# A change to a kernel

A Trainium2 kernel in raw Bass. Each change is traced through the code before it is run; then its result is given, and at the end why.

## The inputs

From the reference program:

~~~python
D_MODEL = 1024
BATCH = 1
SEQ = 1024
DEPTH = 1
DEC_BATCH = 1
DEC_SEQ = 32
PAST_LEN = 128
CHUNK = 64
D_POOL = 512
N_POOL_GROUPS = 4
POOL_GROUP = D_POOL // N_POOL_GROUPS
POOL_WINDOWS = (2, 4, 8, 16)
POOL_HIST = max(POOL_WINDOWS) - 1
D_CONV = 512
CONV_WIDTH = 31
CONV_HIST = CONV_WIDTH - 1
N_EXPERT_GROUPS = 4
EXPERTS_PER_GROUP = 8
TOP_K_INNER = 2
D_EXPERT = 256
IN_COLS = D_POOL + 2 * D_CONV + 2 * D_MODEL
RMS_EPS = 1e-6
LN_EPS = 1e-5
kernel_name = "gated_pool_conformer_hiermoe_stream"
_drawn_inputs = setup_inputs
def setup_inputs(seed: int = 0) -> dict:
    key = jax.random.key(seed)
    ks = jax.random.split(key, 24)
    n = lambda k, s, sc: jax.random.normal(k, s, jnp.float32) * sc
    G, E, F = N_EXPERT_GROUPS, EXPERTS_PER_GROUP, D_EXPERT
    return {
        'x_prompt': n(ks[0], (BATCH, SEQ, D_MODEL), 1.0),
        'x_sample': n(ks[1], (DEC_BATCH, DEC_SEQ, D_MODEL), 1.0),
        'state_pool': n(ks[2], (DEPTH, DEC_BATCH, POOL_HIST, D_POOL), 1.0),
        'state_conv': n(ks[3], (DEPTH, DEC_BATCH, CONV_HIST, D_CONV), 0.5),
        'g_mix': 1.0 + n(ks[4], (DEPTH, D_MODEL), 0.05),
        'w_in': n(ks[5], (DEPTH, D_MODEL, IN_COLS), D_MODEL ** -0.5),
        'w_pool_grp': n(ks[6], (DEPTH, N_POOL_GROUPS, POOL_GROUP, POOL_GROUP), POOL_GROUP ** -0.5),
        'pool_scale': 1.0 + n(ks[7], (DEPTH, D_POOL), 0.1),
        'w_pool_out': n(ks[8], (DEPTH, D_POOL, D_MODEL), D_POOL ** -0.5),
        'w_dw': n(ks[9], (DEPTH, CONV_WIDTH, D_CONV), CONV_WIDTH ** -0.5),
        'b_dw': n(ks[10], (DEPTH, D_CONV), 0.02),
        'ln_g': 1.0 + n(ks[11], (DEPTH, D_CONV), 0.05),
        'ln_b': n(ks[12], (DEPTH, D_CONV), 0.02),
        'w_conv_out': n(ks[13], (DEPTH, D_CONV, D_MODEL), D_CONV ** -0.5),
        'w_out': n(ks[14], (DEPTH, D_MODEL, D_MODEL), D_MODEL ** -0.5),
        'g_ffn': 1.0 + n(ks[15], (DEPTH, D_MODEL), 0.05),
        'w_rg': n(ks[16], (DEPTH, D_MODEL, G), D_MODEL ** -0.5),
        'b_rg': n(ks[17], (DEPTH, G), 0.01),
        'w_re': n(ks[18], (DEPTH, D_MODEL, G * E), D_MODEL ** -0.5),
        'b_re': n(ks[19], (DEPTH, G * E), 0.01),
        'w_gate': n(ks[20], (DEPTH, G, E, D_MODEL, F), D_MODEL ** -0.5),
        'w_up': n(ks[21], (DEPTH, G, E, D_MODEL, F), D_MODEL ** -0.5),
        'w_down': n(ks[22], (DEPTH, G, E, F, D_MODEL), F ** -0.5),
        'g_final': 1.0 + n(ks[23], (D_MODEL,), 0.05),
    }
def setup_inputs(seed=0):
    import zlib
    import numpy as np
    out = dict(_drawn_inputs(seed))
    spreads = {}
    factors = {'ln_b': 4.574, 'b_re': 3.455, 'b_rg': 5.94}
    for name, (base, spread) in spreads.items():
        noise = np.random.default_rng([zlib.crc32(name.encode()), seed]).standard_normal(out[name].shape)
        drawn = base * np.exp(spread * noise) if base else spread * noise
        out[name] = __import__('jax').numpy.asarray(drawn.astype(out[name].dtype))
    for name, factor in factors.items():
        out[name] = (out[name] * factor).astype(out[name].dtype)
    return out
~~~

## The kernel

This version passes the check below. Parts that the changes do not touch are left out, as marked.

~~~python
from contextlib import ExitStack
import concourse.bass as bass
from concourse import mybir
ACT = mybir.ActivationFunctionType
ALU = mybir.AluOpType
AX = mybir.AxisListType
F32 = mybir.dt.float32
F32R = mybir.dt.float32r
BF16 = mybir.dt.bfloat16
U32 = mybir.dt.uint32
I32 = mybir.dt.int32
P = 128
D = 1024
KD = D // P
# ... lines 15 to 17 left out
T = SEQ + DEC
# ... lines 19 to 21 left out
CH = T // 3
CHUNKS = 3
D_POOL = 512
D_CONV = 512
GR = D_POOL // P
PH = 15
CW = 31
HIST = CW - 1
UW = PH + SEQ + PH + DEC
VW = HIST + SEQ + HIST + DEC
CWID = SEQ + HIST + DEC
G = 4
E = 8
GE = G * E
F = 256
KF = F // P
NR = G + GE
CAP = 104
# ... lines 40 to 47 stand in the diff
EARLY = 6
BATCHES = ((0, EARLY), (EARLY, TILES))
WIDE = max(b - a for a, b in BATCHES)
RMS_EPS = 1e-6
LN_EPS = 1e-5
def build(nc, I, O):
    with ExitStack() as ctx:
        def sem(name):
            return ctx.enter_context(nc.semaphore(name))
        cursor = [16512]
        def region(nbytes):
            o = cursor[0]
            cursor[0] += (nbytes + 31) // 32 * 32
            assert cursor[0] <= 229344, cursor
            return o
        def at(name, shape, dt, offset):
            return nc.alloc_sbuf_tensor_at(name, shape, dt, offset=offset)
        def small(name, shape, dt=F32):
# ... lines 66 to 73 left out
        r_yp = region(2 * GR * T * 4)
        r_w = region(6 * KD * P * 4)
        r_s = region(2 * T * 4)
# ... lines 77 to 86 left out
        xs = at("xs", [P, XS, D], F32, r_yp)
        xn = at("xn", [P, XN, D], F32, r_yp + XS * D * 4)
        g_mix_b = at("g_mix_b", [P, D], F32, r_yp + (XS + XN) * D * 4)
        squares = at("squares", [P, D], F32, r_s)
        first_root = at("first_root", [P, 1], F32, r_s + 2 * D * 4)
        r_x = r_m + 30304
        W_AT = [(r_w + s * 4096, r_w + 12288 + s * 4096) for s in range(3)] + [(r_x, r_s + 4096)]
        w_raw = [at(f"w_raw{s}", [P, KD, P], F32, a) for s, (a, b) in enumerate(W_AT)]
        w_lo = [at(f"w_lo{s}", [P, KD, P], F32R, a) for s, (a, b) in enumerate(W_AT)]
        w_hi = [at(f"w_hi{s}", [P, KD, P], F32R, b) for s, (a, b) in enumerate(W_AT)]
# ... lines 97 to 103 left out
        assert 2 * UW * 4 <= 8704 and r_win + 8704 + T * 4 <= r_x
        d_hi = at("d_hi", [P, GR, T], F32R, r_yp)
        d_lo = at("d_lo", [P, GR, T], F32R, r_yp + GR * T * 4)
        y_hi = at("y_hi", [P, GR, T], F32R, r_yp)
        y_lo = at("y_lo", [P, GR, T], F32R, r_yp + GR * T * 4)
# ... lines 109 to 112 left out
        S = at("S", [P, 2, T], F32, r_s)
# ... lines 114 to 116 left out
        ln_pairs = at("ln_pairs", [P, 2, 2, LN_W], F32, r_s)
        ln_total = at("ln_total", [P, 2, LN_W], F32, r_s + 16 * LN_W)
        assert 24 * LN_W <= 2 * T * 4
        xr = at("xr", [P, 2, 512], F32, r_s)
        WO_AT = [[r_yp + q * 2 * T * 4 for q in range(4)], [r_uv + q * 8192 for q in range(4)]]
        wo_raw = [[at(f"wo_raw{h}{q}", [P, 2, 512], F32, o) for q, o in enumerate(WO_AT[h])] for h in range(2)]
        wo_lo = [[at(f"wo_lo{h}{q}", [P, 2, 512], F32R, o) for q, o in enumerate(WO_AT[h])] for h in range(2)]
        wo_hi = [[at(f"wo_hi{h}{q}", [P, 2, 512], F32R, o + 4096) for q, o in enumerate(WO_AT[h])] for h in range(2)]
        Gc = [at(f"Gc{j}", [P, T], F32, r_yp + (2 + j) * T * 4) for j in range(6)] + [S[:, 0, :], S[:, 1, :]]
# ... lines 126 to 136 left out
        h2 = at("h2", [P, 2, D], F32, r_w)
        h2T = at("h2T", [P, 2, KD, P], F32, r_w + 8192)
        g_ffn_b = at("g_ffn_b", [P, D], F32, r_w + 16384)
        w_r = at("w_r", [P, KD, NR], F32, r_w + 20480)
        b_r = at("b_r", [P, NR], F32, r_w + 21632)
        L = at("L", [P, TILES, NR], F32, r_w + 21792)
        squares2 = at("squares2", [P, D], F32, r_s + 4096)
# ... lines 144 to 168 left out
        assert cur[0] <= r_wo + 4096
        N9 = [P, TILES]
        nmax = const("nmax", [P, 1], start=r_s + 8192)
        np_f = const("np_f", [P, 1])
        swap = const("swap", N9)
        assert cur[0] <= r_s + 8448
        tg = const("tg", [P, WIDE, G], start=r_w + 23104)
        gm = const("gm", [P, WIDE])
        best = const("best", [P, TILES, E])
        at_best = const("at_best", [P, TILES, E], U32)
        pair = const("pair", [P, 2, WIDE])
        g_col = const("g_col", [P, KD])
        assert cur[0] <= r_w + 24576
        Ek = const("Ek", [P, 2, TILES, GE], start=r_yp + 28320)
        A = const("A", [P, TILES, GE], BF16)
        tmp = const("tmp", [P, 2, WIDE, GE])
        assert cur[0] <= r_yp + 32768
        slot_f = const("slot_f", [P, CAP], start=r_yp + 32768)
        rank = const("rank", [P, 2, TILES])
        gmax = const("gmax", N9)
        dg = const("dg", [P, TILES, G])
        zsum = const("zsum", N9)
        ex = const("ex", N9)
        den = const("den", N9)
        ge8 = const("ge8", [P, PASSES - 1])
        assert cur[0] <= r_yp + 33792
        slot_rows = const("slot_rows", [P, 2, TILES, 2, GE], BF16, start=r_uv + 32768)
        assert cur[0] <= r_yp
        w_off = [r_yp, r_h, r_h + 24576, r_uv]
        wgu = [at(f"wgu{u}", [P, 2, KD, F], F32, w_off[u]) for u in range(WB)]
# ... lines 199 to 210 stand in the diff
        act_out = at("act_out", [P, F], F32, r_w + 1024)
        AT_hi = at("AT_hi", [P, KF, P], F32R, r_w + 2048)
        AT_lo = at("AT_lo", [P, KF, P], F32R, r_w + 3072)
        end_AT = [at("end_AT_hi", [P, KF, P], F32R, r_h + 57344), at("end_AT_lo", [P, KF, P], F32R, r_h + 58368)]
        wdn_hi = [at("wdn_hi0", [P, D], F32R, r_w + 20480), at("wdn_hi1", [P, D], F32R, r_w + 12288)]
        end_hi = [at(f"end_hi{c}", [P, D], F32R, r_h + 49152 + c * 4096) for c in range(KF)]
        wdn_lo = [at(f"wdn_lo{u}", [P, KF, D], F32R, w_off[u] + 16384) for u in range(WB)]
        FIRST_AT = [r_yp + t * 4096 for t in range(4)] + [r_h + t * 4096 for t in range(4)] + [r_yp + 16384]
        SECOND_AT = [r_uv + t * 4096 for t in range(TILES - 1)] + [r_w + 4096]
        yy = [[at(f"yy{k}{t}", [P, D], F32, (FIRST_AT, SECOND_AT)[k][t]) for t in range(TILES)] for k in range(2)]
        wts = const("wts", [P, TILES, 2], start=r_h + 65536)
        g_idx = const("g_idx", [P, GE])
        wrap = const("wrap", [P, GE])
        found = const("found", [P, GE])
        s_idx = const("s_idx", [P, GE])
        g_now = const("g_now", [P, 4], U32)
        s_now = const("s_now", [P, WB], U32)
        np_i = const("np_i", [P, 2], I32)
        share = const("share", [P, TILES, 2])
        assert cur[0] <= r_m
        g_fin_b = at("g_fin_b", [P, D], F32, r_h + 61440)
        sq3 = at("sq3", [P, 2, D], F32, r_s)
        half_sums = at("half_sums", [P, 2], F32, r_s + 8192)
# ... lines 234 to 237 left out
        ps = ctx.enter_context(nc.psum_tensor("ps", [P, 8, 512], F32))
# ... lines 239 to 269 left out
        s_tail = sem("s_tail")
# ... lines 271 to 324 left out
        s_tx = sem("s_tx")
        s_xtA = sem("s_xtA")
        s_xtD = sem("s_xtD")
# ... lines 328 to 331 left out
        s_dnhi = sem("s_dnhi")
        s_dnlo = sem("s_dnlo")
        s_down = sem("s_down")
        s_yA = sem("s_yA")
        s_yD = sem("s_yD")
# ... lines 337 to 355 left out
        s_ys = [sem(f"s_ys{u}") for u in range(WB)]
# ... lines 357 to 363 left out
        def wait(eng, s, v):
            if not isinstance(v, int) or v > 0:
                eng.wait_ge(s, v)
# ... lines 367 to 388 left out
        def first(it):
            return isinstance(it, int) and it == 0
        def last(i, u):
            return isinstance(i, int) and i == GE // WB - 1 and u == WB - 1
        def ending(i, u):
            return isinstance(i, int) and i == GE // WB - 1 and u >= WB - 2
# ... lines 395 to 418 left out
        AT_PANEL = {p: m for m, p in enumerate(PANELS)}
# ... lines 420 to 428 left out
        EV_A = {p: i + 1 for i, p in enumerate(ev_A)}
        EV_D = {p: i + 1 for i, p in enumerate(ev_D)}
# ... lines 431 to 452 left out
        LAST_CO = NPAN - 1
        w_po_v = I["w_pool_out"][0].rearrange("(k p) m -> p k m", p=P)
        w_co_v = I["w_conv_out"][0].rearrange("(k p) m -> p k m", p=P)
        w_out_v = I["w_out"][0].rearrange("(k p) m -> p k m", p=P)
        M_TILES = [(0, 2), (2, 5), (5, TILES - 1)]
        def by_tile(j, a, b):
            return M[:, j, a * P:b * P].rearrange("p (t c) -> p t c", c=P)
        def m_ready(t):
            return KD - 1 + next(c + 1 for c in range(CHUNKS) if t < M_TILES[c][1] or c == CHUNKS - 1)
        TAIL = [8, 1, 3, 5, 0, 2, 4, 6, 7]
        SECOND_ORDER = [8, 1, 3, 0, 5, 2, 4, 6, 7]
        LN_PIECES = [(a, min(LN_W, CWID - a)) for a in range(0, CWID, LN_W)]
        END = TAIL[-1]
        ADDED = [t for t in TAIL[:-1] if t not in SUMMED]
        FIRST_ADDS = ADDED + [END]
        LEFT, RIGHT = slice(0, 512), slice(512, 1024)
        def total(t, n):
            return ps[:, t:t + 2, :].rearrange("p h d -> p (h d)") if t in SUMMED else x1[0:n, t, :]
# ... lines 471 to 477 stand in the diff
        RANK_BANK = (7, 3)
        FIND_BANK, FIND_AGAIN = 2, 4
        @block.sync
        def _(sp):
            def panel_load(m):
                s, K = slot_of(m), depth(m)
                if m > FIRST:
                    sp.wait_ge(s_mm, mm_count(slot_before(m), 2))
                sp.dma_start(w_raw[s][:, 0:K], panel_source(m)).then_inc(s_w[s], 16)
            def wo_load(h, q):
                sp.dma_start(wo_raw[h][q][:], w_out_v[:, 2 * q:2 * q + 2, h * 512:(h + 1) * 512]).then_inc(s_wo[h][q], 16)
            def residual_load(n):
                h, t = divmod(n, TILES)
                src, rows = x_rows(t)
                sp.dma_start(xr[0:rows, n % 2, :], src[:, h * 512:(h + 1) * 512]).then_inc(s_xr[n % 2], 16)
            for t in range(TILES):
                src, n = x_rows(t)
                if t >= XS:
# ... lines 496 to 501 left out
                if t == 5:
                    for q, v in enumerate(("b_dw", "ln_g", "ln_b", "pool_scale")):
# ... lines 504 to 548 left out
            def load(e, it, u, which, wait_used=True):
                parts = ((gate_v, wgu[u][:, 0], s_gp, PAIRS), (up_v, wgu[u][:, 1], s_gp, PAIRS), (down_v, wdn[u][:], s_down, 1))
                for n, (src, dst, s_used, each) in enumerate(parts):
                    if n not in which:
                        continue
                    if wait_used:
                        wait(sp, s_used, (it - WB + 1) * each)
                    s1 = src[e] if isinstance(e, int) else src[bass.ds(e, 1)].rearrange("a p k f -> (a p) k f")
# ... lines 557 to 559 left out
            for n in range(2 * TILES):
# ... lines 561 to 564 left out
                if h == 1 and t >= 2:
                    h2_store(t - 2)
                    for u, part in EARLY_LOADS[t]:
                        sp.wait_ge(s_o, TILES + 3 * u)
                        load(u * E, 0, u, (part,), False)
            h2_store(TILES - 2)
            load(2 * E, 0, 2, (2,), False)
            h2_store(TILES - 1)
            sp.wait_ge(s_o, 2 * TILES)
            load((WB - 1) * E, 0, WB - 1, (0, 1, 2), False)
            sp.wait_ge(s_sC, 2)
            for q, of in enumerate(("prompt", "sample")):
                sp.dma_start(O["new_conv_" + of][0, 0], ends_out[0:HIST, q, :]).then_inc(s_tail, 16)
                sp.dma_start(O["new_pool_" + of][0, 0], ends_out[HIST:HIST + PH, q, :]).then_inc(s_tail, 16)
            sp.wait_ge(s_xg[0], 16)
            for u in range(WB):
                load(u * E + 1, WB + u, u, (0, 1))
                if u > 0:
                    load((u - 1) * E + 1, WB + u - 1, u - 1, (2,))
            with sp.Fori(2, GE // WB) as i:
                for u in range(WB):
                    it = i * WB + u
                    load(u * E + i, it, u, (0, 1))
                    if u > 0:
                        load((u - 1) * E + i, it - 1, u - 1, (2,))
                    else:
                        load((WB - 1) * E + i - 1, it - 1, WB - 1, (2,))
# ... lines 592 to 595 left out
            with sp.If(n_pass > 1):
                with sp.Fori(1, n_pass) as p:
                    with sp.Fori(0, GE // WB) as i:
                        for u in range(WB):
                            load(u * E + i, p * GE + i * WB + u, u, (0, 1, 2))
# ... lines 601 to 603 left out
            for u in range(WB):
                sp.wait_ge(s_ys[u], more * (16 * (GE // WB)) + 16 * (GE // WB - 1))
            for t in range(4):
                rows_back(0, t, s_yf)
            sp.wait_ge(s_tx, n_pass * (2 * GE))
# ... lines 609 to 611 left out
            for u in range(WB):
                sp.wait_ge(s_ys[u], n_pass * (16 * (GE // WB)))
            for t in SECOND_ORDER:
                rows_back(1, t, s_yy[t])
            for i, t in enumerate(TAIL[:-1]):
                store(i, t)
            for h, cols in enumerate((LEFT, RIGHT)):
# ... lines 619 to 621 left out
            sp.wait_ge(s_tail, 64)
        @block.gpsimd
        def _(pool):
# ... lines 625 to 670 left out
            def x1_times_g(t, h):
                n = P if t < TILES - 1 else LAST
                pool.wait_ge(s_res, h * TILES + t + 1)
                cols = slice(h * 512, (h + 1) * 512)
# ... lines 675 to 706 left out
            def scatter(p, i, u):
                it = p * GE + i * WB + u
                pool.wait_ge(s_yA, it + 1)
                pool.wait_ge(s_yD, it + 1)
                pool.reg_add(s_bound, pool.zero_reg, 2 * T - 1)
                pool.indirect_dma_start(out=YK, out_offset=bass.IndirectOffsetOnAxis(ap=s_now[0:CAP, u:u + 1], axis=0),
                                        in_=Y[u][0:CAP, :], in_offset=None,
                                        bounds_check=s_bound, oob_is_err=False).then_inc(s_ys[u], 16)
# ... lines 715 to 733 left out
        def _(act):
            def h_hi_copy(t):
                n = P if t < TILES - 1 else LAST
                act.wait_ge(s_xT, t + 1)
                for q in range(2):
                    a = act.activation(h_hi[:, 4 * q:4 * q + 4, t * P:t * P + n], turned(t, q, n), ACT.Copy)
                a.then_inc(s_hhi, 1)
            def split_hi(m):
                s, K = slot_of(m), depth(m)
                act.wait_ge(s_w[s], 16 * load_count(m))
                act.activation(w_hi[s][:, 0:K], w_raw[s][:, 0:K], ACT.Copy).then_inc(s_whi, 1)
# ... lines 745 to 751 left out
            for t in range(TILES):
# ... lines 753 to 760 left out
                if t == 6:
                    act.wait_ge(s_ident, 2)
                    grow(V, 0, 0, 0, HIST, ACT.Copy)
                if t == 8:
                    grow(U, GR - 1, 2, 0, PH, ACT.Copy)
                    grow(V, 0, 0, 1, HIST, ACT.Copy)
# ... lines 767 to 777 left out
            act.activation(grp_hi[:], grp_raw[:], ACT.Copy).then_inc(s_grphi, 1)
            grow(U, GR - 1, 2, 1, PH, ACT.Copy)
            grow(V, 0, 0, 2, HIST, ACT.Sigmoid)
            grow(U, GR - 1, 2, 2, PH, ACT.Copy)
            def diff_hi(n):
                g = GR - 1 - n
                act.wait_ge(s_diff, n + 1)
                act.activation(d_hi[:, g, :], diff[:], ACT.Copy).then_inc(s_dhi, 1)
            def group_hi(i):
                g, c = GRP[i]
                act.wait_ge(s_grp, i + 1)
                act.activation(y_hi[:, g, c * CH:(c + 1) * CH], ps[:, 6 + i % 2, 0:CH], ACT.Copy,
# ... lines 790 to 793 left out
            def evict(m, c):
# ... lines 795 to 797 left out
                elif kind == "u":
                    grow(U, j, m, c, PH, ACT.Copy)
# ... lines 800 to 807 left out
            def ln_square(p):
                a, w = LN_PIECES[p]
                act.wait_ge(s_cen, p + 1)
                wait(act, s_qsum, p)
                act.activation(ln_sq[:, :, 0:w], C[:, :, a:a + w], ACT.Square).then_inc(s_csq, 1)
            def ln_root(p):
                w = LN_PIECES[p][1]
                act.wait_ge(s_var, p + 1)
                wait(act, s_norm, p)
# ... lines 817 to 826 left out
            def m_hi(j):
                act.wait_ge(s_madd, 3 * (j + 1))
                act.activation(m_parts[:, 0, j], by_tile(j, 0, TILES - 1), ACT.Copy)
                act.activation(m_parts_end[:, 0, j], M[:, j, FULL:T], ACT.Copy).then_inc(s_mhi, 1)
            def wo_split_hi(h, q):
                act.wait_ge(s_wo[h][q], 16)
                act.activation(wo_hi[h][q][:], wo_raw[h][q][:], ACT.Copy).then_inc(s_wohi, 1)
# ... lines 834 to 882 left out
            for c in range(CHUNKS):
                act.wait_ge(s_madd, 3 * (KD - 1) + c + 1)
                a, b = M_TILES[c]
                op = act.activation(m_parts[:, 0, KD - 1, a:b], by_tile(KD - 1, a, b), ACT.Copy)
                if c == CHUNKS - 1:
                    op = act.activation(m_parts_end[:, 0, KD - 1], M[:, KD - 1, FULL:T], ACT.Copy)
# ... lines 889 to 891 left out
            def h2_turned(t):
                n = P if t < TILES - 1 else LAST
                act.wait_ge(s_h2T, t + 1)
                wait(act, s_lg, t - 1)
                for q in range(2):
                    src = ps[:, 4 + q, :].rearrange("p (k t) -> p k t", k=4)[:, :, 0:n]
                    a = act.activation(h2T[:, t % 2, 4 * q:4 * q + 4, 0:n], src, ACT.Copy)
                a.then_inc(s_h2c, 1)
            def h2_scaled(t):
# ... lines 901 to 903 left out
                act.activation(h2[0:n, t % 2, :], h2[0:n, t % 2, :], ACT.Copy, scale=rstd[0:n, t:t + 1]).then_inc(s_h2e, 1)
            def rows_low(q):
                lo, hi = BATCHES[q]
                for k in range(2):
                    act.wait_ge(s_ek, 2 * q + k + 1)
                    act.activation(slot_rows[:, k, lo:hi, 1], Ek[:, k, lo:hi], ACT.Copy, scale=row_lo[:]).then_inc(s_lo, 1)
            for t in range(TILES):
# ... lines 911 to 914 left out
                wait(act, s_sq2, t)
# ... lines 916 to 924 left out
            def gate_hi(it, u, loads, j):
                act.wait_ge(s_wl[u], 32 * loads)
                wait(act, s_gp, (it - 1) * PAIRS + j + 1)
                act.activation(wgu_hi[j][:], wgu[u][:, :, PIECES[j], :], ACT.Copy).then_inc(s_gh, 1)
            act.wait_ge(s_h2st[1], 16 * (TILES // 2))
            act.wait_ge(s_lg, TILES)
            for j in range(PAIRS):
                act.wait_ge(s_wl[0], 32)
                act.activation(wgu_hi[j][:], wgu[0][:, :, PIECES[j], :], ACT.Copy).then_inc(s_gh, 1)
            rows_low(1)
            act.wait_ge(s_sT, 1)
            for q in range(2):
                op = act.activation(ends_out[:, q, :], ps[0:HIST + PH, 4 + 2 * q, :], ACT.Copy)
            op.then_inc(s_sC, 1)
            def exponentials():
                act.wait_ge(s_ra, 1)
                act.activation(dg[:], dg[:], ACT.Exp).then_inc(s_re, 1)
                act.wait_ge(s_ra, 2)
# ... lines 943 to 957 stand in the diff
                act.wait_ge(s_tact, it + 1)
                if out is AT_hi:
# ... lines 960 to 976 stand in the diff
                if last(i, u):
                    act.wait_ge(s_tx, 2 * it + 2)
                    down_hi(p, i, u, end_hi)
                act.wait_ge(s_gp, (it + 1) * PAIRS)
                wait(act, s_prod, it)
                act.activation(sg[0:CAP, :], ps[0:CAP, 2 + b, 0:F], ACT.Silu).then_inc(s_sg, 1)
                if not last(i, u):
                    x_turned(it + 1)
                    for j in range(AHEAD, PAIRS):
                        gate_hi(it + 1, (u + 1) % WB, p * (GE // WB) + i + (u + 1) // WB + 1, j)
                if last(i, u):
# ... lines 988 to 1000 stand in the diff
            def one(p):
                if not isinstance(p, int):
                    for j in range(PAIRS):
                        gate_hi(p * GE, 0, p * (GE // WB) + 1, j)
                x_turned(p * GE)
                if isinstance(p, int):
                    exponentials()
# ... lines 1008 to 1014 stand in the diff
                    for q, t in enumerate(SUMMED):
                        act.activation(w_diag[:, q, k, :], ident[:], ACT.Copy, scale=wts[:, t, k:k + 1]).then_inc(s_wd, 1)
                act.activation(end_diag[:], ident[:], ACT.Copy, scale=wts[:, END, 1:2]).then_inc(s_wd, 1)
                act.activation(sumsq[:, 0:1], eps_rms[:], ACT.Sqrt)
                for i, t in enumerate(TAIL[:-1]):
                    n = P if t < TILES - 1 else LAST
                    if t in SUMMED:
                        act.wait_ge(s_ps, SUMMED.index(t) + 1)
                    else:
                        act.wait_ge(s_fa, ADDED.index(t) + 1)
                    wait(act, s_fq, i - 1)
                    act.activation(sq3[0:n, i % 2, :], total(t, n), ACT.Square, accum_out=sumsq[0:n, t:t + 1]).then_inc(s_fq, 1)
                    act.wait_ge(s_fq, i + 1)
                    act.activation(rstd[0:n, t:t + 1], sumsq[0:n, t:t + 1], ACT.Sqrt, scale=1.0 / D,
                                   bias=eps_rms[0:n, :]).then_inc(s_fs, 1)
                act.wait_ge(s_fa, len(ADDED) + 1)
                act.activation(sq3[:, 0, LEFT], x1[:, END, LEFT], ACT.Square, accum_out=half_sums[:, 0:1]).then_inc(s_fq, 1)
                act.wait_ge(s_ps, len(SUMMED) + 1)
# ... lines 1033 to 1037 left out
        def _(dve):
# ... lines 1039 to 1178 left out
            halves = [0]
            def ln_add(src, q, w, s_done):
                dve.tensor_tensor(ln_pairs[:, q, :, 0:w], src[:, 0:2], src[:, 2:4], ALU.add).then_inc(s_half, 1)
                halves[0] += 1
                dve.wait_ge(s_half, halves[0])
                dve.tensor_tensor(ln_total[:, q, 0:w], ln_pairs[:, q, 0, 0:w], ln_pairs[:, q, 1, 0:w], ALU.add).then_inc(s_done, 1)
            def ln_mean_sum(p):
# ... lines 1186 to 1189 left out
                wait(dve, s_mean, p)
                ln_add(C[:, :, a:a + w], 0, w, s_csum)
            def ln_square_sum(p):
                w = LN_PIECES[p][1]
                dve.wait_ge(s_csq, p + 1)
                wait(dve, s_var, p)
# ... lines 1196 to 1311 left out
            def h2_tile(t):
                dve.wait_ge(s_rs2, t + 1)
                wait(dve, s_h2st[t % 2], 16 * (t // 2))
# ... lines 1315 to 1332 left out
            def choose(q):
# ... lines 1334 to 1346 left out
                chain(dve.scalar_tensor_tensor(out=only.rearrange("p t (g e) -> p t g e", g=G),
                                               in0=tgb.unsqueeze(3).to_broadcast((P, nb, G, E)), scalar=-1.0e30, in1=le,
# ... lines 1349 to 1422 left out
                dve.tensor_tensor(ex[:], best[:, :, 1], best[:, :, 0], ALU.subtract).then_inc(s_ra, 1)
                dve.wait_ge(s_cnt, 1)
                chain(dve.tensor_reduce(nmax[:], ps[:, 5, 0:GE], AX.X, ALU.max))
                chain(dve.tensor_tensor(ge8[:], nmax[:].to_broadcast((P, PASSES - 1)), thr[:], ALU.is_gt))
                chain(dve.tensor_reduce(np_f[:], ge8[:], AX.X, ALU.add))
                dve.tensor_scalar(np_i[:, 1:2], np_f[:], 0.0, None, ALU.add)
                dve.tensor_scalar(np_i[:, 0:1], np_f[:], 1.0, None, ALU.add).then_inc(s_np, 1)
                dve.wait_ge(s_re, 2)
                chain(dve.tensor_reduce(zsum[:], dg[:], AX.X, ALU.add))
                chain(dve.tensor_scalar(den[:], ex[:], 1.0, None, ALU.add))
                chain(dve.tensor_tensor(den[:], den[:], zsum[:], ALU.mult))
                dve.scalar_tensor_tensor(out=share[:, :, 0], in0=swap[:], scalar=0.5, in1=ex[:], op0=ALU.is_lt, op1=ALU.max)
                dve.tensor_tensor(share[:, :, 1], swap[:], ex[:], ALU.max)
                chain(dve.reciprocal(den[:], den[:]))
                chain(dve.tensor_tensor(wts[:], share[:], den[:].unsqueeze(2).to_broadcast((P, TILES, 2)), ALU.mult))
            def gate_lo(it, u, j):
                dve.wait_ge(s_gh, it * PAIRS + j + 1)
                dve.tensor_tensor(wgu_lo[u][:, :, PIECES[j], :], wgu[u][:, :, PIECES[j], :], wgu_hi[j][:].bitcast(F32),
# ... lines 1441 to 1452 stand in the diff
                return ap[0:rows, e:e + 1] if isinstance(e, int) else ap[0:rows, bass.ds(e, 1)]
# ... lines 1454 to 1473 stand in the diff
                it = p * GE + i * WB + u
                b = u % 2
                if not (isinstance(i, int) and i == GE // WB - 1):
                    g_column(u * E + i + 1, u)
                if last(i, u):
                    down_lo(it, u, end_hi)
                dve.wait_ge(s_sg, it + 1)
                wait(dve, s_tact, it)
                dve.tensor_tensor(act_out[0:CAP, :], sg[0:CAP, :], ps[0:CAP, 2 + b, F:2 * F], ALU.mult).then_inc(s_prod, 1)
                nu = (u + 1) % WB
                if not last(i, u):
                    x_turned(it + 1)
                    for j in range(AHEAD, PAIRS):
                        gate_lo(it + 1, nu, j)
                if last(i, u):
                    dve.wait_ge(s_tx, 2 * it)
# ... lines 1490 to 1499 stand in the diff
                    for j in range(AHEAD):
                        gate_lo(it + 2, (u + 2) % WB, j)
            def one(p):
                step_no = [0]
                def prep(op):
                    step_no[0] += 1
                    op.then_inc(s_prep, 1)
                    dve.wait_ge(s_prep, p * PREP + step_no[0])
                if not isinstance(p, int):
                    for k in range(2):
                        placed(k, 0, TILES).then_inc(s_where, 1)
                dve.wait_ge(s_rows, p + 1)
                if isinstance(p, int):
                    dve.wait_ge(s_ct, 2)
                slots = ps[0:CAP, FIND_BANK if isinstance(p, int) else FIND_AGAIN, 0:4 * GE]
                parts = slots.rearrange("p (h e) -> p e h", h=4)
                by_group = parts.rearrange("p (g e) h -> p g e h", g=G)
                offset = 0.0 if isinstance(p, int) else TOP
                if isinstance(p, int):
                    with nc.allow_low_precision(reason="row numbers are whole numbers below 4096"):
                        dve.tensor_reduce(g_now[0:CAP, 0:WB], by_group[:, :, 0, :], AX.X, ALU.add).then_inc(s_gc, WB)
                prep(dve.tensor_reduce(found[0:CAP], parts, AX.X, ALU.add))
                prep(dve.tensor_scalar(wrap[0:CAP], found[0:CAP], TOP - offset, pad_add[0:CAP, :], ALU.is_ge, ALU.mult))
                prep(dve.scalar_tensor_tensor(out=g_idx[0:CAP], in0=found[0:CAP], scalar=offset, in1=wrap[0:CAP],
                                              op0=ALU.add, op1=ALU.add))
                if not isinstance(p, int):
                    dve.tensor_copy(g_now[0:CAP, 0:WB], g_idx[0:CAP].rearrange("p (g e) -> p g e", g=G)[:, :, 0]).then_inc(s_gc, WB)
                prep(dve.tensor_scalar(s_idx[0:CAP], found[0:CAP], 2.0, 2.0 * offset, ALU.mult, ALU.add))
                prep(dve.tensor_reduce(wrap[0:CAP], slots[:, 2 * GE:4 * GE].rearrange("p (h e) -> p e h", h=2), AX.X, ALU.add))
                prep(dve.scalar_tensor_tensor(out=s_idx[0:CAP], in0=wrap[0:CAP], scalar=0.0, in1=s_idx[0:CAP],
                                              op0=ALU.is_lt, op1=ALU.add))
                prep(dve.tensor_scalar(rank[:], rank[:], -float(CAP), None, ALU.add))
                if isinstance(p, int):
                    dve.wait_ge(s_cnt, 1)
                for j in range(PAIRS):
                    gate_lo(p * GE, 0, j)
                x_turned(p * GE)
                if isinstance(p, int):
                    passes_and_weights()
# ... lines 1539 to 1545 stand in the diff
            def add_expert(t, k, cols, s_done):
                n = rows_of(t)
                dve.scalar_tensor_tensor(out=x1[0:n, t, cols], in0=yy[k][t][0:n, cols], scalar=wts[0:n, t, k:k + 1],
                                         in1=x1[0:n, t, cols], op0=ALU.mult, op1=ALU.add).then_inc(s_done, 1)
            def add_first(t):
                dve.wait_ge(s_yf, 16 * TILES)
                add_expert(t, 0, slice(0, D), s_f1)
            def add_second(t):
                dve.wait_ge(s_yy[t], 16)
                dve.wait_ge(s_f1, FIRST_ADDS.index(t) + 1)
                add_expert(t, 1, LEFT if t == END else slice(0, D), s_fa)
            def finish(t):
                i, n = TAIL.index(t), rows_of(t)
                dve.wait_ge(s_fs, i + 1)
                dve.reciprocal(rstd[0:n, t:t + 1], rstd[0:n, t:t + 1]).then_inc(s_fr, 1)
                dve.wait_ge(s_fr, i + 1)
                dve.scalar_tensor_tensor(out=x1[0:n, t, :], in0=total(t, n), scalar=rstd[0:n, t:t + 1],
                                         in1=g_fin_b[0:n, :], op0=ALU.mult, op1=ALU.mult).then_inc(s_fo, 1)
# ... lines 1564 to 1590 left out
        def _(pe):
            def product(m, c, hi, lo):
                s, K = slot_of(m), depth(m)
                for k in range(K):
                    for q, (a, r) in enumerate(((w_hi, hi), (w_hi, lo), (w_lo, hi))):
# ... lines 1596 to 1644 left out
            def grouped(i):
# ... lines 1646 to 1653 left out
                for q, (a, r) in enumerate(((grp_hi, d_hi), (grp_hi, d_lo), (grp_lo, d_hi))):
                    op = pe.matmul(ps[:, 6 + i % 2, 0:CH], a[:, g, :], r[:, g, c * CH:(c + 1) * CH], start=(q == 0), stop=(q == 2))
                op.then_inc(s_grp, 1)
            def mean(p):
                w = LN_PIECES[p][1]
                pe.wait_ge(s_csum, p + 1)
                wait(pe, s_cen, p)
                pe.matmul(ps[:, 6, 0:w], ln_mean[:], ln_total[:, 0, 0:w], start=True, stop=True).then_inc(s_mean, 1)
            def variance(p):
                w = LN_PIECES[p][1]
                pe.wait_ge(s_qsum, p + 1)
                wait(pe, s_lstd, p)
# ... lines 1666 to 1689 left out
            def h2_turn(t):
                n = P if t < TILES - 1 else LAST
                pe.wait_ge(s_res, TILES + t + 1)
                wait(pe, s_h2c, t)
# ... lines 1694 to 1697 left out
            def logits(t):
# ... lines 1699 to 1702 left out
                wait(pe, s_lrow, t)
# ... lines 1704 to 1735 left out
            def out_part(n, ks):
                h, t = divmod(n, TILES)
                for k in ks:
# ... lines 1739 to 1746 left out
                    else:
                        o = 2 * KD * FULL + k * 2 * LAST
                        both = hT[:, o:o + P]
                        terms = ((both, wo_hi), (both, wo_lo))
                    for q, (a, w) in enumerate(terms):
# ... lines 1752 to 1778 left out
            logits(TILES - 2)
            h2_turn(TILES - 1)
            ranks_before()
            logits(TILES - 1)
            find(0)
            pe.wait_ge(s_lrow, TILES)
            pe.wait_ge(s_sC, 1)
            for q in range(2):
                for g in range(GR):
                    m = pe.transpose(ps[0:HIST + PH, 4 + 2 * q, g * P:(g + 1) * P], ends[:, q, g, :], ident[:])
            m.then_inc(s_sT, 1)
            keep_running(0, 1)
            ranks(1)
            keep_running(0, 3)
            find(1).then_inc(s_rows, 1)
            for t in range(TILES):
                m = pe.matmul(ps[:, 5, 0:GE], one_b[:], A[:, t, :], start=(t == 0), stop=(t == TILES - 1))
            m.then_inc(s_cnt, 1)
# ... lines 1797 to 1803 stand in the diff
                    m = pe.transpose(ps[:, c // 4, (c % 4) * P:(c % 4) * P + r], X[0:r, u, c * P:(c + 1) * P], ident[0:r, 0:r])
                    if c % 4 == 3:
                        m.then_inc(s_tx, 1)
            def act_turn(it, u):
                pe.wait_ge(s_prod, it + 1)
                turned_in = act_out[0:CAP, :].rearrange("r (p c) -> r c p", c=KF)
                for c in range(KF):
                    m = pe.transpose(ps[:, 2 + u % 2, c * P:c * P + CAP], turned_in[:, c, :], ident[0:CAP, 0:CAP])
                m.then_inc(s_tact, 1)
            def down(it, u, halves, turned, columns=(0, 1)):
                A_hi, A_lo = turned
                b = u % 2
                pe.wait_ge(s_act, it + 1)
                wait(pe, s_yA, it - 1)
                wait(pe, s_yD, it - 1)
                pe.wait_ge(s_dnlo, it + 1)
                for h in columns:
                    cols = slice(h * 512, (h + 1) * 512)
                    for c in range(KF):
                        for q, (a, w) in enumerate(((A_hi, halves[c][:, cols]), (A_lo, halves[c][:, cols]),
                                                    (A_hi, wdn_lo[u][:, c, cols]))):
                            m = pe.matmul(ps[0:CAP, 4 + 2 * b + h, :], a[:, c, 0:CAP], w, start=(c + q == 0),
                                          stop=(c == KF - 1 and q == 2))
                if columns[-1] == 1:
                    m.then_inc(s_down, 1)
            def step(p, i, u):
                it = p * GE + i * WB + u
                b = u % 2
# ... lines 1832 to 1851 stand in the diff
                if last(i, u):
                    down(it - 1, u - 1, wdn_hi, (AT_hi, AT_lo), (0,))
                    act_turn(it, u)
                    down(it - 1, u - 1, wdn_hi, (AT_hi, AT_lo), (1,))
                else:
                    if not (isinstance(i, int) and i == 0 and u == 0):
                        down(it - 1, (u - 1) % WB, wdn_hi, (AT_hi, AT_lo))
                    act_turn(it, u)
            def one(p):
                if isinstance(p, int):
                    keep_running(0, 14)
                else:
                    wait(pe, s_yA, p * GE)
                    for k in range(2):
                        pe.wait_ge(s_where, 2 * p + 2 + k + 1)
                        for t in range(TILES):
                            m = pe.matmul(ps[0:CAP, FIND_AGAIN, 2 * k * GE:2 * (k + 1) * GE], where[:, k, t, :],
                                          slot_rows[:, k, t].rearrange("p h e -> p (h e)"),
# ... lines 1870 to 1873 left out
                n = pass_count(pe) if isinstance(p, int) else None
# ... lines 1875 to 1890 left out
            def tail(passes):
                residual(0)
                residual(2)
                pe.wait_ge(s_yA, passes * GE)
                pe.wait_ge(s_yD, passes * GE)
# ... lines 1896 to 1929 left out
~~~

## The check

Each version is built for the chip and then run in the instruction-level simulator with its race detector on. The run must end, and the outputs must be finite and agree with the reference within bounds. A version can fail by a data race, a semaphore race, a deadlock, NaN or inf, wrong values, a read of memory that it has not written, or a refusal by the build. The simulator fills memory that was never written with NaN and refuses most reads of bytes that still belong to an earlier tile.

## Change 1, to the kernel above

~~~diff
--- before.py
+++ after.py
@@ -40,8 +40,7 @@
 PASSES = (T + CAP - 1) // CAP
 TOP = 2048.0
 WB = 4
-WHOLE = 1
-PIECES = [slice(c, min(c + 2, KD)) for c in range(WHOLE, KD, 2)]
+PIECES = [slice(c, c + 2) for c in range(0, KD, 2)]
 PAIRS = len(PIECES)
 AHEAD = 2
 SUMMED = (0, 2, 4, 6)
@@ -199,12 +198,10 @@
         wdn = [at(f"wdn{u}", [P, KF, D], F32, w_off[u] + 16384) for u in range(WB)]
         X = at("X", [P, 4, D], F32, r_h + 49152)
         Y = [at(f"Y{u}", [P, D], F32, o) for u, o in enumerate((r_uv + 24576, r_uv + 28672, r_s + 4352, r_wo))]
-        XT = at("XT", [P, WHOLE, P], F32, r_yp + 24576)
-        XT_hi = at("XT_hi", [P, KD - WHOLE, P], F32R, r_yp + 24576 + WHOLE * P * 4)
-        XT_lo = at("XT_lo", [P, KD - WHOLE, P], F32R, r_yp + 24576 + KD * P * 4)
-        assert 24576 + (2 * KD - WHOLE) * P * 4 <= 32768
+        XT_hi = at("XT_hi", [P, KD, P], F32R, r_yp + 24576)
+        XT_lo = at("XT_lo", [P, KD, P], F32R, r_yp + 28672)
         wgu_lo = [at(f"wgu_lo{u}", [P, 2, KD, F], F32R, w_off[u]) for u in range(WB)]
-        wgu_hi = [at(f"wgu_hi{j}", [P, 2, 2, F], F32R, (r_w + 4096, r_w + 8192, r_s, r_w + 16384)[j])[:, :, 0:PIECES[j].stop - PIECES[j].start]
+        wgu_hi = [at(f"wgu_hi{j}", [P, 2, 2, F], F32R, (r_w + 4096, r_w + 8192, r_s, r_w + 16384)[j])
                   for j in range(PAIRS)]
         where = at("where", [P, 2, TILES, CAP], BF16, r_yp + 24576)
         sg = at("sg", [P, F], F32, r_w)
@@ -471,7 +468,7 @@
         def act_turned(u):
             return ps[:, 2 + u % 2, 0:KF * P].rearrange("p (c t) -> p c t", c=KF)[:, :, 0:CAP]
         def split_chunks(rows=P):
-            return ps[:, 0:2, :].rearrange("p b (c t) -> p (b c) t", c=4)[:, WHOLE:KD, 0:CAP]
+            return ps[:, 0:2, :].rearrange("p b (c t) -> p (b c) t", c=4)[:, :, 0:CAP]
         BIAS, LN_G, LN_B, SCALE = 0, GR, 2 * GR, 3 * GR
         AT_TAPS, AT_CONV, AT_VECS = PH, PH + CW, PH + CW + HIST
         PREP = 7
@@ -943,15 +940,12 @@
                 act.activation(ex[:], ex[:], ACT.Exp).then_inc(s_re, 1)
                 act.activation(sumsq[:, 0:1], eps_rms[:], ACT.Silu)
             def x_turned(it):
-                act.wait_ge(s_tx, 2 * it + 1)
+                if first(it):
+                    for n, part in enumerate((slice(0, 4), slice(4, KD))):
+                        act.wait_ge(s_tx, n + 1)
+                        act.activation(XT_hi[:, part, 0:CAP], split_chunks()[:, part], ACT.Copy).then_inc(s_xtA, 1)
+                    return
                 wait(act, s_gp, it * PAIRS)
-                act.activation(XT[:, :, 0:CAP], ps[:, 0, :].rearrange("p (c t) -> p c t", c=4)[:, 0:WHOLE, 0:CAP],
-                               ACT.Copy).then_inc(s_xtA, 1)
-                if first(it):
-                    act.activation(XT_hi[:, 0:4 - WHOLE, 0:CAP], split_chunks()[:, 0:4 - WHOLE], ACT.Copy).then_inc(s_xtA, 1)
-                    act.wait_ge(s_tx, 2 * it + 2)
-                    act.activation(XT_hi[:, 4 - WHOLE:, 0:CAP], split_chunks()[:, 4 - WHOLE:], ACT.Copy).then_inc(s_xtA, 1)
-                    return
                 act.wait_ge(s_tx, 2 * it + 2)
                 act.activation(XT_hi[:, :, 0:CAP], split_chunks(), ACT.Copy).then_inc(s_xtA, 1)
             def at_hi(u, it, out):
@@ -960,17 +954,20 @@
                     wait(act, s_down, it)
                 act.activation(out[:, :, 0:CAP], act_turned(u), ACT.Copy).then_inc(s_athi, 1)
             n_pass = []
-            def y_out(it, u, uses):
+            def y_out(it, u, uses, shared):
                 act.wait_ge(s_down, it + 1)
                 wait(act, s_ys[u], 16 * uses)
                 if isinstance(it, int) and it == 0:
                     act.wait_ge(s_tail, 64)
-                act.activation(Y[u][0:CAP, 0:512], ps[0:CAP, 4 + 2 * (u % 2), :], ACT.Copy).then_inc(s_yA, 1)
+                b = 4 + 2 * (u % 2)
+                if shared:
+                    act.activation(Y[u][0:CAP, 0:512], ps[0:CAP, b, :], ACT.Copy).then_inc(s_yA, 1)
+                else:
+                    act.activation(Y[u][0:CAP, :].rearrange("p (h d) -> p h d", h=2), ps[0:CAP, b:b + 2, :], ACT.Copy).then_inc(s_yA, 1)
             def down_hi(p, i, u, halves):
                 act.wait_ge(s_wn[u], 16 * (p * (GE // WB) + i + 1))
                 for c in range(KF):
-                    op = act.activation(halves[c][:], wdn[u][:, c, :], ACT.Copy)
-                op.then_inc(s_dnhi, 1)
+                    act.activation(halves[c][:], wdn[u][:, c, :], ACT.Copy).then_inc(s_dnhi, 1)
             def step(p, i, u):
                 it = p * GE + i * WB + u
                 b = u % 2
@@ -988,13 +985,14 @@
                     at_hi(u, it, end_AT[0])
                 if last(i, u) and isinstance(p, int):
                     n_pass.append(pass_count(act))
-                if not (isinstance(i, int) and i == 0 and u == 0):
-                    y_out(it - 1, (u - 1) % WB, p * (GE // WB) + i + (u - 1) // WB)
-                if not last(i, u):
+                if last(i, u):
+                    y_out(it - 1, (u - 1) % WB, p * (GE // WB) + i + (u - 1) // WB, True)
+                else:
                     at_hi(u, it, AT_hi)
-                if not last(i, u):
                     wait(act, s_down, it)
                     down_hi(p, i, u, wdn_hi)
+                    if not (isinstance(i, int) and i == 0 and u == 0):
+                        y_out(it - 1, (u - 1) % WB, p * (GE // WB) + i + (u - 1) // WB, False)
                 if not ending(i, u):
                     for j in range(AHEAD):
                         gate_hi(it + 2, (u + 2) % WB, p * (GE // WB) + i + (u + 2) // WB + 1, j)
@@ -1008,7 +1006,7 @@
                 for j in range(AHEAD):
                     gate_hi(p * GE + 1, 1, p * (GE // WB) + 1, j)
                 groups(act, step, p)
-                y_out(p * GE + GE - 1, WB - 1, (p + 1) * (GE // WB) - 1)
+                y_out(p * GE + GE - 1, WB - 1, (p + 1) * (GE // WB) - 1, True)
                 return n_pass[0]
             def tail(passes):
                 for k in range(2):
@@ -1441,12 +1439,12 @@
                                   ALU.subtract).then_inc(s_gl, 1)
             def x_turned(it):
                 if first(it):
-                    for n, part in enumerate((slice(0, 4 - WHOLE), slice(4 - WHOLE, KD - WHOLE))):
-                        dve.wait_ge(s_xtA, n + 2)
+                    for n, part in enumerate((slice(0, 4), slice(4, KD))):
+                        dve.wait_ge(s_xtA, n + 1)
                         dve.tensor_tensor(XT_lo[:, part, 0:CAP], split_chunks()[:, part], XT_hi[:, part, 0:CAP].bitcast(F32),
                                           ALU.subtract).then_inc(s_xtD, 1)
                     return
-                dve.wait_ge(s_xtA, 2 * it + 3)
+                dve.wait_ge(s_xtA, it + 2)
                 wait(dve, s_gp, it * PAIRS)
                 dve.tensor_tensor(XT_lo[:, :, 0:CAP], split_chunks(), XT_hi[:, :, 0:CAP].bitcast(F32), ALU.subtract).then_inc(s_xtD, 1)
             def column(ap, e, rows=CAP):
@@ -1454,20 +1452,21 @@
             def g_column(e, u):
                 dve.tensor_copy(g_now[:, u:u + 1], column(g_idx, e, P)).then_inc(s_gc, 1)
             n_pass = []
-            def y_out(it, u, uses, e):
+            def y_out(it, u, uses, e, shared):
+                wait(dve, s_ys[u], 16 * uses)
+                if not shared:
+                    dve.tensor_copy(s_now[0:CAP, u:u + 1], column(s_idx, e)).then_inc(s_yD, 1)
+                    return
+                dve.tensor_copy(s_now[0:CAP, u:u + 1], column(s_idx, e))
                 dve.wait_ge(s_down, it + 1)
-                wait(dve, s_ys[u], 16 * uses)
-                if isinstance(it, int) and it == 0:
-                    dve.wait_ge(s_tail, 64)
-                dve.tensor_copy(s_now[0:CAP, u:u + 1], column(s_idx, e))
                 dve.tensor_copy(Y[u][0:CAP, 512:1024], ps[0:CAP, 5 + 2 * (u % 2), :]).then_inc(s_yD, 1)
             def at_lo(u, it, parts):
                 dve.wait_ge(s_athi, it + 1)
                 dve.tensor_tensor(parts[1][:, :, 0:CAP], act_turned(u), parts[0][:, :, 0:CAP].bitcast(F32),
                                   ALU.subtract).then_inc(s_act, 1)
             def down_lo(it, u, halves):
-                dve.wait_ge(s_dnhi, it + 1)
                 for c in range(KF):
+                    dve.wait_ge(s_dnhi, it * KF + c + 1)
                     op = dve.tensor_tensor(wdn_lo[u][:, c, :], wdn[u][:, c, :], halves[c][:].bitcast(F32), ALU.subtract)
                 op.then_inc(s_dnlo, 1)
             def step(p, i, u):
@@ -1490,10 +1489,11 @@
                     at_lo(u, it, end_AT)
                 if last(i, u) and isinstance(p, int):
                     n_pass.append(pass_count(dve))
-                if not (isinstance(i, int) and i == 0 and u == 0):
-                    y_out(it - 1, (u - 1) % WB, p * (GE // WB) + i + (u - 1) // WB, (u - 1) * E + i if u > 0 else (WB - 1) * E + i - 1)
                 if not last(i, u):
                     at_lo(u, it, (AT_hi, AT_lo))
+                if not (isinstance(i, int) and i == 0 and u == 0):
+                    y_out(it - 1, (u - 1) % WB, p * (GE // WB) + i + (u - 1) // WB, (u - 1) * E + i if u > 0 else (WB - 1) * E + i - 1,
+                          last(i, u))
                 if not last(i, u):
                     down_lo(it, u, wdn_hi)
                 if not ending(i, u):
@@ -1539,7 +1539,7 @@
                 for j in range(AHEAD):
                     gate_lo(p * GE + 1, 1, j)
                 groups(dve, step, p)
-                y_out(p * GE + GE - 1, WB - 1, (p + 1) * (GE // WB) - 1, GE - 1)
+                y_out(p * GE + GE - 1, WB - 1, (p + 1) * (GE // WB) - 1, GE - 1, True)
                 return n_pass[0]
             def rows_of(t):
                 return P if t < TILES - 1 else LAST
@@ -1797,7 +1797,7 @@
             def x_turn(it, u, quarter):
                 pe.wait_ge(s_xg[u], 16 * (quarter + 1))
                 if not first(it):
-                    pe.wait_ge(s_xtA, 2 * it + 1)
+                    pe.wait_ge(s_xtA, it + 1)
                     pe.wait_ge(s_xtD, it + 1)
                 for c in range(KD):
                     r = P if c == 0 else CAP
@@ -1832,20 +1832,18 @@
                 both = ps[0:CAP, 2 + b, :].rearrange("p (h f) -> p h f", h=2)
                 if isinstance(i, int) and i == 0 and u == 0:
                     pe.wait_ge(s_prep, (p + 1) * PREP)
-                pe.wait_ge(s_xtA, 1 if first(it) else 2 * it + 2)
+                pe.wait_ge(s_xtA, 1 if first(it) else it + 2)
                 wait(pe, s_act, it - 1)
                 pe.wait_ge(s_wl[u], 32 * (p * (GE // WB) + i + 1))
-                for c in range(WHOLE):
-                    pe.matmul(both, XT[:, c, 0:CAP], wgu[u][:, :, c, :], start=(c == 0), stop=False)
                 pe.wait_ge(s_xtD, 1 if first(it) else it + 2)
                 for j in range(PAIRS):
-                    if first(it) and j == 1:
+                    if first(it) and j == PAIRS // 2:
                         pe.wait_ge(s_xtD, 2)
                     pe.wait_ge(s_gl, it * PAIRS + j + 1)
                     for k, c in enumerate(range(PIECES[j].start, PIECES[j].stop)):
                         for q, (a, w) in enumerate(((XT_hi, wgu_hi[j][:, :, k, :]), (XT_lo, wgu_hi[j][:, :, k, :]),
                                                     (XT_hi, wgu_lo[u][:, :, c, :]))):
-                            m = pe.matmul(both, a[:, c - WHOLE, 0:CAP], w, start=(c + q == 0), stop=(c == KD - 1 and q == 2))
+                            m = pe.matmul(both, a[:, c, 0:CAP], w, start=(c + q == 0), stop=(c == KD - 1 and q == 2))
                     m.then_inc(s_gp, 1)
                 if not last(i, u):
                     x_turn(it + 1, (u + 1) % WB, p * (GE // WB) + i + (u + 1) // WB)
~~~

### Trace

1. The hunks in order.
 - Constants: `WHOLE` goes; `PIECES` becomes (0:2),(2:4),(4:6),(6:8).
 - Buffers: `XT` goes; `XT_hi` and `XT_lo` have 8 chunks; `wgu_hi[j]` is a full [P,2,2,F].
 - `split_chunks` covers all 8 chunks of banks 0 and 1.
 - ACT `x_turned`: `s_xtA` rises 2 for the first expert, then 1 each.
 - ACT `y_out`: `shared` selects half of Y or all of it, two banks. `down_hi` raises `s_dnhi` per chunk.
 - ACT `step`: `y_out` moves behind `at_hi` and `down_hi`; the closing `y_out` is shared.
 - DVE: new `s_xtA` counts; `y_out` unshared only copies `s_now`; `down_lo` waits per chunk; `y_out` moves behind `at_lo`.
 - PE: new `s_xtA` counts; the plain F32 matmul over chunk 0 goes.

2. Piece count. Old `range(1, 8, 2)` gives four pieces, new `range(0, 8, 2)` gives four. `PAIRS` stays 4, so `s_gp`, `s_gh` and `s_gl` keep their totals, and four offsets serve `wgu_hi`.

3. Space. `XT_hi` is 8*128*4 = 4096 bytes, r_yp+24576 to 28672; `XT_lo` 28672 to 32768, where `slot_f` begins. `wgu_hi[3]` fills r_w+16384 to 20480, ending where `wdn_hi0` starts; `wgu_hi[0]` is 4096 to 8192, `[1]` 8192 to 12288, where `wdn_hi1` begins. `wgu_hi[2]` ends at r_s+4096, below `Y[2]` at r_s+4352. Nothing overlaps among live buffers.

4. Does the longer `XT_lo` hit setup data still in use? It now writes to 28672+7*512+416 = 32672, over `Ek`, `A` and `tmp` (31200 to 32736). `A` is read by the PE count matmul; DVE has `dve.wait_ge(s_cnt, 1)` before `x_turned(p * GE)`. The printed user of `Ek` besides DVE is ACT `rows_low`, issued before ACT's own first `x_turned`, whose `s_xtA` DVE awaits. `XT_hi` lies over `where` (2*9*104*2 = 3744 bytes): the first write waits for `s_tx` >= 1, from a PE transpose behind `find(1)`, and PE matmuls complete in order. The users of `tmp` are left out.

5. `wgu_hi[3]` lies on `g_ffn_b`. ACT waits `s_lg` >= TILES before any `gate_hi`; the last logits follow DVE's h2 work that reads `g_ffn_b`, and for Pool's reads of it ACT's own `h2_scaled` waits `s_xg8`. `wgu_hi[1]` over `h2T` is covered by the `s_lg` wait.

6. Count `s_xtA`. Expert 0 brings 2, expert 1 brings 3, expert n brings n+2.
 - PE `x_turn(1)` waits `it + 1` = 2, both ACT reads of expert 0; `s_xtD` >= 2 gives both DVE reads.
 - `x_turn(17)` waits 18 = expert 16 done. `x_turn(31)` waits 32 = expert 30 done. At `it` = 32 in a second pass it waits 33 = expert 31.
 - `step` and DVE wait `it + 2`, this expert's copy.
 Could PE wait on something issued behind it? `x_turn(it + 1)` stands after expert it's matmuls; ACT's copy for it was issued a step earlier. No cycle.

7. First expert. ACT copies chunks 0 to 3 (bank 0) at `s_tx` 1 and 4 to 7 (bank 1) at 2; DVE follows at `s_xtA` 1 and 2. ACT may read bank 1 while DVE reads bank 0, distinct banks. PE: pieces 0 and 1 use chunks 0 to 3 under `s_xtD` >= 1; `if first(it) and j == PAIRS // 2` waits 2 before chunk 4. Since `s_xtD` 2 follows `s_xtA` 2, both halves are there.

8. Accumulation. With the plain matmul gone, `start=(c + q == 0)` is true exactly at chunk 0, term 0, the group's first, and `stop` at chunk 7, q 2. The output is 512 columns in one bank. The Trainium skill's PSUM page has the first matmul of a group clear the bits; that holds. Does chunk 0 of the weights get both parts? Piece 0 is now in `gate_hi` and `gate_lo`, and `wgu_lo[u]` is written in place only after `s_gh`. `wgu_hi[j][:, :, k, :]` has k in 0..1 for every piece. Values go through the same three-term split as the other seven chunks.

9. Reuse of `XT_hi` later: `wait(act, s_gp, it * PAIRS)` stands before the copy, so expert it-1's matmuls are through.

10. Unshared `y_out` on ACT. Views [104,2,512] on both sides match; banks 4,5 or 6,7. At step 1: `s_down` >= 1, `s_tail` >= 64, then all of Y[0]. PE's `down(2)` on the same banks waits `s_yA` >= 1, so the read is over; `down(it)` generally waits `it - 1`. DVE's `y_out` does not touch these banks for experts 0 to 29. For 30 and 31 ACT takes the left bank and DVE the right, the old arrangement.

11. ACT now writes the right half of Y, formerly DVE's. Y[2] ends at r_s+8448 and covers `nmax`, `np_f`, `swap` at r_s+8192. Are DVE reads of `swap` finished? ACT writes Y[2] after `s_down` >= 3, which needs `s_act` from DVE's `at_lo`, behind `passes_and_weights` in DVE's strict queue. Ordered. Y[3] over the constants at r_wo is equally behind `s_down` >= 4; those constants are left out.

12. DVE lost `s_tail` and, for unshared calls, `s_down`. The `s_tail` wait protected Y[0], which DVE no longer writes at expert 0. `at_lo` now runs before any `s_down` wait: is AT_lo still being read by `down(it-1)`? It waits `s_athi`, and ACT's `at_hi` waits `s_down` >= it for `AT_hi`. Closed through ACT.

13. `s_now`. Column u is overwritten after `wait(dve, s_ys[u], 16 * uses)`; expert 4 waits 16, the scatter of expert 0. `s_yD` now fires from that copy, and `scatter` waits both `s_yA` and `s_yD` at it+1, so offsets and data are both there. In the shared form the increment sits on the later copy in the same FIFO.

14. `s_dnhi`: KF = 2 per expert. Expert 0 waits 1, 2; expert 15 waits 31, 32; expert 31 waits 63, 64, from `end_hi` through the same helper. DVE overwrites chunk 0 while ACT reads chunk 1: different bytes. `wdn_hi` reuse still has `wait(act, s_down, it)` in front.

15. Deadlock through the new ACT order? Step 5: `at_hi(5)` needs `s_tact` 6, PE behind `down(4)`. That needs `s_act` 5 and `s_dnlo` 5 (step 4), and `s_yA` and `s_yD` >= 3, from `y_out(2)` in step 3. All issued before. Last step: PE runs `down(30)` left, `act_turn(31)`, then right and `s_down`; `at_hi(31)` precedes the `y_out(30)` that waits 31. DVE's `at_lo(31)` likewise precedes its own. `down(31)` needs `s_yA` 30, from step 30. No cycle.

16. A second pass: PE waits `s_yA` >= p*32 before bank 4 is written; expert 30's left bank is read by then, and DVE's right bank is 5. `PREP` is 7 and seven `prep` calls stand.

17. The forecast: the riskiest new access is ACT writing the whole of Y from two banks, closed by `s_down` before it and by `wait(pe, s_yA, it - 1)` after it. No fault follows from the printed lines; the remainder is unseen uses of `s_xtA` or `tmp`. A pass is expected.

Verdict before the run: it passes the check (chance of passing: 88 in 100).

### Result

The version passed the check. It also gave the right result on a Trainium2 chip.

## Why change 1 passed

A near version failed with a data race:

~~~text
PsumBankConflict: PSUM bank conflict (core 0): DVE READ(ps) and the earlier Activation READ(ps) both use PSUM bank 0, partitions 0-31, and nothing orders them: the earlier instruction is Activation instruction #281 and engine DVE is only synchronized with Activation instructions through #280.
Prior Instruction I-1626 : ACT Activation wait:S[s_tx]>=1 out=[dt.float32r@XT_hi_186_set+256:[[1024, 128], [128, 2], [1, 104]]] in=[dt.float32@ps_set+256:[[4096, 128], [128, 2], [1, 104]], 0, 1, 0] func=ActivationFunctionType.Copy  update:S[s_xtA]++1
[cut]
~~~

From that version to this one (the hunks that bear on the fault; 2 others are left out):

~~~diff
--- before.py
+++ after.py
@@ -942,6 +942,6 @@
             def x_turned(it):
                 if first(it):
-                    for n, part in enumerate(PIECES):
-                        act.wait_ge(s_tx, n // 2 + 1)
+                    for n, part in enumerate((slice(0, 4), slice(4, KD))):
+                        act.wait_ge(s_tx, n + 1)
                         act.activation(XT_hi[:, part, 0:CAP], split_chunks()[:, part], ACT.Copy).then_inc(s_xtA, 1)
                     return
@@ -1440,10 +1440,10 @@
             def x_turned(it):
                 if first(it):
-                    for n, part in enumerate(PIECES):
+                    for n, part in enumerate((slice(0, 4), slice(4, KD))):
                         dve.wait_ge(s_xtA, n + 1)
                         dve.tensor_tensor(XT_lo[:, part, 0:CAP], split_chunks()[:, part], XT_hi[:, part, 0:CAP].bitcast(F32),
                                           ALU.subtract).then_inc(s_xtD, 1)
                     return
-                dve.wait_ge(s_xtA, PAIRS + it)
+                dve.wait_ge(s_xtA, it + 2)
                 wait(dve, s_gp, it * PAIRS)
                 dve.tensor_tensor(XT_lo[:, :, 0:CAP], split_chunks(), XT_hi[:, :, 0:CAP].bitcast(F32), ALU.subtract).then_inc(s_xtD, 1)
~~~

The easiest place to break was the first expert's split in `x_turned`, where ACT and DVE both read the transposed rows in PSUM. `split_chunks()` lays chunks 0 to 3 in bank 0 and chunks 4 to 7 in bank 1. The line `for n, part in enumerate((slice(0, 4), slice(4, KD))):`, the same on both engines, makes each part one whole bank. DVE's `dve.wait_ge(s_xtA, n + 1)` then follows ACT's only read of that bank. While DVE reads bank 0, ACT can at most be reading bank 1.

The near version looped over `PIECES`, two chunks at a time. ACT's second copy, Activation #281, reads `ps_set+256` with two steps of 128: chunks 2 and 3, still bank 0. It waits `s_tx` >= 1, as the first part did. DVE had synchronized only through #280, so its read, likely of part 0 after `s_xtA` >= 1, met #281 in the same bank.

The rule comes from the message, and the Trainium skill's page on PSUM agrees: two engines on one bank and 32-partition quadrant collide, a ScalarE read against a VectorE read included, even at disjoint columns. The near version on a chip: not run.

The trace in hindsight. The forecast was right. Step 7 decided it: ACT on bank 1 while DVE is on bank 0, "distinct banks", which is exactly what the near version lacked. The recounts in step 6 (2, then 3, then n+2) hold too. The last step named the two-bank write of Y as the riskiest access; the near run shows the split read was the more fragile one.

Step 4 left the users of `tmp` open and step 11 the constants at r_wo, both on left-out lines; the pass reports no fault there. The order of the first transpose behind `find(1)` in step 4 also leans on left-out lines.

To carry over. When a PSUM read shared by ACT and DVE is split into parts with one semaphore step per part, check that parts the two engines can read at the same time lie in different banks or 32-partition quadrants: disjoint columns of one bank and quadrant still conflict, even between two reads.
